# A change to a kernel

A Trainium2 kernel in raw Bass. Each change is traced through the code before it is run; then its result is given, and at the end why.

## The inputs

From the reference program:

~~~python
D_MODEL = 1024
BATCH = 1
SEQ = 256
DEPTH = 2
HEAD_DIM = 64
V_DIM = 2 * HEAD_DIM
ATTN_W = D_MODEL // 2
N_HEADS = ATTN_W // V_DIM
QK_W = N_HEADS * 2 * HEAD_DIM
CONV_W = D_MODEL // 2
CONV_K = 3
N_CONV_GROUPS = 8
D_FF = (((8 * D_MODEL) // 3 + 255) // 256) * 256
NUM_BUCKETS = 32
MAX_EXACT = NUM_BUCKETS // 2
MAX_DISTANCE = 128
Q_BLOCK = 128
NORM_EPS = 1e-6
SUBLN_EPS = 1e-5
COL_SIZES = (QK_W, QK_W, ATTN_W, CONV_W, CONV_W, CONV_W, D_MODEL, D_MODEL)
IN_COLS = sum(COL_SIZES)
kernel_name = "hybrid_diffattn_shortconv_macaron"
_drawn_inputs = setup_inputs
def setup_inputs(seed: int = 0) -> dict:
    key = jax.random.key(seed)
    ks = jax.random.split(key, 24)
    nrm = lambda k, shape, fan_in, s=1.0: jax.random.normal(k, shape, jnp.float32) * (s * fan_in ** -0.5)
    gain = lambda k, shape: 1.0 + 0.05 * jax.random.normal(k, shape, jnp.float32)
    return {
        "x": jax.random.normal(ks[0], (BATCH, SEQ, D_MODEL), jnp.float32),
        "norm_ffn1_g": gain(ks[1], (DEPTH, D_MODEL)),
        "ffn1_w_gate": nrm(ks[2], (DEPTH, D_MODEL, D_FF), D_MODEL),
        "ffn1_w_up": nrm(ks[3], (DEPTH, D_MODEL, D_FF), D_MODEL),
        "ffn1_w_down": nrm(ks[4], (DEPTH, D_FF, D_MODEL), D_FF),
        "norm_mix_g": gain(ks[5], (DEPTH, D_MODEL)),
        "w_in": nrm(ks[6], (DEPTH, D_MODEL, IN_COLS), D_MODEL),
        "lambda_q1": 0.1 * jax.random.normal(ks[7], (DEPTH, HEAD_DIM), jnp.float32),
        "lambda_k1": 0.1 * jax.random.normal(ks[8], (DEPTH, HEAD_DIM), jnp.float32),
        "lambda_q2": 0.1 * jax.random.normal(ks[9], (DEPTH, HEAD_DIM), jnp.float32),
        "lambda_k2": 0.1 * jax.random.normal(ks[10], (DEPTH, HEAD_DIM), jnp.float32),
        "subln_g": gain(ks[11], (DEPTH, V_DIM)),
        "rel_bias": 0.5 * jax.random.normal(ks[12], (NUM_BUCKETS, N_HEADS), jnp.float32),
        "conv_w": nrm(ks[13], (DEPTH, CONV_K, CONV_W), CONV_K),
        "w_branch_attn": nrm(ks[14], (DEPTH, ATTN_W, D_MODEL), ATTN_W),
        "w_branch_conv": nrm(ks[15], (DEPTH, CONV_W, D_MODEL), CONV_W),
        "w_out": nrm(ks[16], (DEPTH, D_MODEL, D_MODEL), D_MODEL),
        "norm_ffn2_g": gain(ks[17], (DEPTH, D_MODEL)),
        "ffn2_w_gate": nrm(ks[18], (DEPTH, D_MODEL, D_FF), D_MODEL),
        "ffn2_w_up": nrm(ks[19], (DEPTH, D_MODEL, D_FF), D_MODEL),
        "ffn2_w_down": nrm(ks[20], (DEPTH, D_FF, D_MODEL), D_FF),
        "final_g": gain(ks[21], (D_MODEL,)),
    }
def setup_inputs(seed=0):
    import zlib
    import numpy as np
    out = dict(_drawn_inputs(seed))
    spreads = {}
    factors = {'lambda_q2': 5.733}
    for name, (base, spread) in spreads.items():
        noise = np.random.default_rng([zlib.crc32(name.encode()), seed]).standard_normal(out[name].shape)
        drawn = base * np.exp(spread * noise) if base else spread * noise
        out[name] = __import__('jax').numpy.asarray(drawn.astype(out[name].dtype))
    for name, factor in factors.items():
        out[name] = (out[name] * factor).astype(out[name].dtype)
    return out
~~~

## The kernel

This version passes the check below. Parts that the changes do not touch are left out, as marked.

~~~python
import math
from contextlib import ExitStack, contextmanager
import numpy as np
import concourse.bass as bass
from concourse import mybir
F32 = mybir.dt.float32
F32R = mybir.dt.float32r
ACT = mybir.ActivationFunctionType
ALU = mybir.AluOpType
AX = mybir.AxisListType
P = 128
D_MODEL, SEQ, DEPTH = 1024, 256, 2
HEAD_DIM = 64
# ... lines 14 to 29 left out
PAIR = 2
COLS = PAIR * P
UK = 4
RING = 4
# ... lines 34 to 38 left out
DOWN_UNITS = -(-FT // UK)
DOWN_ITERS = KT // PAIR // 2
HALF = D_MODEL // 2
LAST_K = UK * COLS // HALF
LAST_UNITS = FT // LAST_K
LAST_COLS = HALF // 2
ACT_COLS = 448
QKV_ITERS = (2 * QK_W + ATTN_W) // (2 * COLS)
V_ITER = 2 * QK_W // (2 * COLS)
VK = UK * COLS // ATTN_W
CONV_T = CONV_W // P
HEAD_ITERS = N_HEADS
GATE_ITERS = IN_COLS // (2 * COLS) - QKV_ITERS - HEAD_ITERS
BRANCH_ITERS = KT // PAIR // 2
OUT_ITERS = KT // PAIR // 2
GK = UK * COLS // (2 * COLS)
GU_UNITS = KT // GK
# ... lines 56 to 81 left out
def at(t):
    return slice(t, t + PAIR) if isinstance(t, int) else bass.ds(t, PAIR)
# ... lines 84 to 86 left out
    def add(self, n=1):
        self.fixed += n
        return self.now
# ... lines 90 to 93 left out
def loop(eng, n, per, first=0):
    with eng.Fori(first, n) as i:
        before = {c: (c.fixed - first * step, c.moving) for c, step in per.items()}
        for c, step in per.items():
            c.fixed, c.moving = c.fixed - first * step, c.moving + i * step
# ... lines 99 to 103 left out
def wait(eng, *pairs):
    for _, value in pairs:
        if not isinstance(value, int):
            eng.compute_val(value)
    for sem, value in pairs:
        eng.wait_ge(sem, value)
def trunk(nc, x, norm_ffn1_g, ffn1_w_gate, ffn1_w_up, ffn1_w_down, norm_mix_g, w_in,
# ... lines 111 to 113 left out
    with ExitStack() as ctx:
# ... lines 115 to 118 left out
        def sem(name):
            return ctx.enter_context(nc.semaphore(name))
        raw = sb("raw", [RING, UK, COLS])
        w_hi = sb("w_hi", [RING, UK, COLS], F32R)
        w_lo = sb("w_lo", [RING, UK, COLS], F32R)
# ... lines 124 to 202 left out
        mixed = psum("mixed", [2, 2 * SEQ])
# ... lines 204 to 207 left out
        pv_ps = ps_d[:, SEQ:SEQ + QT * V_DIM].rearrange("p (t d) -> p t d", t=QT)
        msq_ps = ps_c[:, 0:SEQ]
        gain_ps = acc[1][:, 1, 0:KT]
        warm_ps = acc[1][:, 0, 0:P]
        turned_x = [ps_c, ps_d, score[:, 0, :], score[:, 1, :]]
        spread = side[0]
        loaded = [sem(f"loaded{s}") for s in range(RING)]
        x_loaded = [sem(f"x_loaded{b}") for b in range(2)]
        gain_loaded, pars_loaded, lam_loaded, table_loaded = (sem(n) for n in (
            "gain_loaded", "pars_loaded", "lam_loaded", "table_loaded"))
        bias_stored, bias_loaded, out_stored = sem("bias_stored"), sem("bias_loaded"), sem("out_stored")
        hi_split = sem("hi_split")
        hid_turned, hid_out = sem("hid_turned"), sem("hid_out")
        hid_back = [sem(f"hid_back{b}") for b in range(2)]
        lo_split = sem("lo_split")
        used = sem("used")
        acc_copied = sem("acc_copied")
        acc_summed = sem("acc_summed")
        gate_ready, silu_done, hid_ready, hid_hi, hid_lo = (sem(n) for n in (
            "gate_ready", "silu_done", "hid_ready", "hid_hi", "hid_lo"))
        x_new, squared, square_added, xg_ready, xm_hi, xm_lo = (sem(n) for n in (
            "x_new", "squared", "square_added", "xg_ready", "xm_hi", "xm_lo"))
        square_joined = sem("square_joined")
        msq_summed, msq_ready, inv_ready = (sem(n) for n in ("msq_summed", "msq_ready", "inv_ready"))
        scored, max_ready, exp_done, prob_ready, prob_turned, prob_copied = (sem(n) for n in (
            "scored", "max_ready", "exp_done", "prob_ready", "prob_turned", "prob_copied"))
        proj_ready = sem("proj_ready")
        rstd_masked, rstd_turned, v_summed = (sem(n) for n in ("rstd_masked", "rstd_turned", "v_summed"))
        pv_done, pv_read = sem("pv_done"), sem("pv_read")
        attn_squared, attn_rstd_ready = sem("attn_squared"), sem("attn_rstd_ready")
        conv_in_ready, conv_started = sem("conv_in_ready"), sem("conv_started")
        pars_ready, onehot_ready = (sem(n) for n in ("pars_ready", "onehot_ready"))
        last_block, gain_all_loaded = sem("last_block"), sem("gain_all_loaded")
        x_blocks, x_out = sem("x_blocks"), sem("x_out")
        x_back, x_kept, y_ready, y_squared, y_first_gained, first_ms_ready = (sem(n) for n in (
            "x_back", "x_kept", "y_ready", "y_squared", "y_first_gained", "first_ms_ready"))
        out_ms_ready, out_inv_ready, out_rstd_ready = (sem(n) for n in (
            "out_ms_ready", "out_inv_ready", "out_rstd_ready"))
        y_by_act, y_by_dve, gain_halved = sem("y_by_act"), sem("y_by_dve"), sem("gain_halved")
        attn_ms_ready, attn_inv_ready, attn_scaled, attn_turned, attn_gained, attn_hi = (sem(n) for n in (
            "attn_ms_ready", "attn_inv_ready", "attn_scaled", "attn_turned", "attn_gained", "attn_hi"))
        mix_lo, conv_ready, conv_hi = sem("mix_lo"), sem("conv_ready"), sem("conv_hi")
        gates_done, merged_ready, merged_hi, merged_lo = (sem(n) for n in (
            "gates_done", "merged_ready", "merged_hi", "merged_lo"))
        vec_step, act_step = sem("vec_step"), sem("act_step")
        ident_zeroed, ident_ready, ones_ready = sem("ident_zeroed"), sem("ident_ready"), sem("ones_ready")
        x_turned, lam_multiplied, lam_summed, lam_exped = (sem(n) for n in (
            "x_turned", "lam_multiplied", "lam_summed", "lam_exped"))
# ... lines 256 to 261 stand in the diff
        def wide(v):
            return v.unsqueeze(1).to_broadcast([P, PAIR, SEQ])
        def columns(v):
            return v.rearrange("(k p) -> p k", p=P)
        def tokens_last(v):
            return v.rearrange("p (a k t n) -> p k t a n", a=QUARTERS, k=PAIR, t=QT)
        def in_quarters(v):
            return v.rearrange("p k (t a n) -> p k t a n", t=QT, a=QUARTERS)
        def down_tiles(n):
            return FT - UK * (DOWN_UNITS - 1) if n < len(DOWN_ORDER) and DOWN_ORDER[n][1] == DOWN_UNITS - 1 else UK
        def cols_of(c):
            return slice(c * HALF, (c + 1) * HALF)
        block = ctx.enter_context(nc.Block())
        @block.sync
        def _(sp):
            split = Count(1)
            slot = [0]
            def load(src):
                s = slot[0] % RING
                middle = src.shape[1] // 2
                halves = src[:, 0:middle], src[:, middle:]
                for half in halves:
                    sp.lower_ap_dma(half)
                wait(sp, (lo_split, split.now))
                sp.dma_start(raw[:, s, 0:middle, :], halves[0]).then_inc(loaded[s], 16)
                sp.dma_start(raw[:, s, middle:2 * middle, :], halves[1]).then_inc(loaded[s], 16)
                split.add()
                slot[0] += 1
            def by_rows(v, n):
                return v.rearrange("p (k h) n -> p k (h n)", k=n)
            def gate_up_unit(wg, wu, l, col, u):
                s = slot[0] % RING
                to = by_rows(raw[:, s, :, :], GK)
                halves = [rows(w, l)[:, u * GK:(u + 1) * GK, bass.ds(col, COLS)] for w in (wg, wu)]
                for half in halves:
                    sp.lower_ap_dma(half)
                wait(sp, (lo_split, split.now))
                sp.dma_start(to[:, :, 0:COLS], halves[0]).then_inc(loaded[s], 16)
# ... lines 300 to 308 stand in the diff
                    for u in range(GU_UNITS):
                        gate_up_unit(wg, wu, l, i * COLS, u)
            def rows(w, l):
                return w[bass.ds(l, 1)].rearrange("o (k p) n -> p (o k) n", p=P)
            def full(w, l, col):
                for k in range(0, KT, UK):
                    load(rows(w, l)[:, k:k + UK, bass.ds(col, COLS)])
            def two_sets(l, wa, a, wb, b, in_turn=False):
                if not in_turn:
                    full(wa, l, a)
                    full(wb, l, b)
                    return
                for k in range(0, KT, UK):
                    load(rows(wa, l)[:, k:k + UK, bass.ds(a, COLS)])
                    load(rows(wb, l)[:, k:k + UK, bass.ds(b, COLS)])
            def values(w, l):
                for k in range(0, KT, VK):
                    s = slot[0] % RING
                    wait(sp, (lo_split, split.now))
                    for n in range(VK):
                        sp.dma_start(by_rows(raw[:, s, :, :], VK)[:, n:n + 1, :], rows(w, l)[
                            :, k + n:k + n + 1, 2 * QK_W:2 * QK_W + ATTN_W]).then_inc(loaded[s], 16)
                    split.add()
                    slot[0] += 1
            def last_down(w, l):
                for c in range(2):
                    for k in range(0, FT, LAST_K):
                        s = slot[0] % RING
                        wait(sp, (lo_split, split.now))
                        for n in range(LAST_K):
                            sp.dma_start(by_rows(raw[:, s, :, :], LAST_K)[:, n:n + 1, :], rows(w, l)[
                                :, k + n:k + n + 1, cols_of(c)]).then_inc(loaded[s], 16)
                        split.add()
                        slot[0] += 1
            def down(w, l, col, units=range(DOWN_UNITS)):
                for k in units:
                    load(rows(w, l)[:, k * UK:min((k + 1) * UK, FT), bass.ds(col, COLS)])
            def downs(w, l):
                for j, units in DOWN_FIRST:
                    down(w, l, j * COLS, units)
                for j in range(2, 2 * DOWN_ITERS):
                    down(w, l, j * COLS)
            def load_x(part_at, sem_at):
                sp.dma_start(x_tok[:, :, part_at],
                             x[0].rearrange("(t p) d -> p t d", p=P)[:, :, part_at]).then_inc(sem_at, 16)
            def first_units(u):
                if u == 0:
                    load_x(slice(COLS, 2 * COLS), x_loaded[0])
                if u == 1:
                    load_x(slice(2 * COLS, D_MODEL), x_loaded[1])
            load_x(slice(0, COLS), x_first)
            for l in range(DEPTH):
                gate_up(ffn1_w_gate, ffn1_w_up, l, None if l else first_units)
                downs(ffn1_w_down, l)
                two_sets(l, w_in, 0, w_in, COLS, in_turn=True)
                two_sets(l, w_in, 2 * COLS, w_in, 3 * COLS)
                values(w_in, l)
                with loop(sp, IN_COLS // (2 * COLS), {split: 4}, QKV_ITERS) as i:
                    two_sets(l, w_in, i * (2 * COLS), w_in, i * (2 * COLS) + COLS)
                with loop(sp, BRANCH_ITERS, {split: 4}) as i:
                    for w in (w_branch_attn, w_branch_conv):
                        for j in range(2):
                            load(rows(w, l)[:, :, bass.ds(i * (2 * COLS) + j * COLS, COLS)])
                for i in range(OUT_ITERS):
                    two_sets(l, w_out, i * (2 * COLS), w_out, i * (2 * COLS) + COLS, in_turn=i == 0)
# ... lines 374 to 378 left out
            for t in range(QT):
                sp.wait_ge(y_by_dve, t + 1)
                sp.dma_start(out[0, t * P:(t + 1) * P, ACT_COLS:], y_tok[:, t, ACT_COLS:]).then_inc(out_stored, 16)
            sp.wait_ge(out_stored, 16 * 2 * QT)
        @block.gpsimd
        def _(pool):
# ... lines 385 to 403 left out
            def shuffles(first=0):
                for k in range(first, GU_ITERS):
# ... lines 406 to 410 left out
            for n, v in enumerate((lambda_q1, lambda_k1, lambda_q2, lambda_k2)):
# ... lines 412 to 475 left out
        def _(act):
            split = Count()
# ... lines 478 to 488 left out
            slot = [0]
            units_done = Count(RING)
            def hi(tiles=UK):
                s = slot[0] % RING
                wait(act, (loaded[s], loads.now + 32), (used, split.now + 1))
                nc.scalar.copy(w_hi[:, s, 0:tiles, :], raw[:, s, 0:tiles, :]).then_inc(hi_split, 1)
                split.add()
                slot[0] += 1
                if slot[0] % RING == 0:
                    loads.add(32)
            def copy_acc(units):
# ... lines 500 to 502 left out
                nc.scalar.copy(acc_lo[s][:, :, :], acc[s][:, :, SEQ:2 * SEQ]).then_inc(acc_copied, 1)
                sets.add()
            def moving_x(t, moving):
# ... lines 506 to 513 left out
                nc.scalar.copy(xm[:, at(t), 0:SEQ], xg[:, at(t), :]).then_inc(xm_hi, 1)
            def rounded_x(t):
# ... lines 516 to 520 left out
                last.then_inc(xm_hi, 1)
# ... lines 522 to 541 left out
            def last_down():
                for u in range(LEAD, 2 * LAST_UNITS):
# ... lines 544 to 550 left out
                    if u - LAST_UNITS in range(XPAIRS):
                        q = u - LAST_UNITS
                        wait(act, (x_back, 16))
                        nc.scalar.copy(y_tok[:, :, q * COLS:(q + 1) * COLS].rearrange(
# ... lines 555 to 582 left out
                squares(2, 1, slice(HALF, HALF + LAST_COLS))
                squares(3, 1, slice(HALF + LAST_COLS, D_MODEL))
                root(1, 2, QT + 3)
                stored(1)
            def rounded(kt, b, moving=False):
# ... lines 588 to 592 left out
                nc.scalar.copy(in_quarters(hm[:, at(kt), 0:SEQ]), tokens_last(back[b])).then_inc(hid_hi, 1)
            def silu_of_set(*needs):
                units_done.add(GU_UNITS)
                wait(act, (used, units_done.now), (acc_summed, sets.now + ACCS), *needs)
                for t in range(QT):
                    nc.scalar.activation(silu[:, t, :], acc[sets.fixed % ACCS][:, t, 0:COLS], ACT.Silu,
                                         scale=rstd_tok[:, t:t + 1]).then_inc(silu_done, 1)
                sets.add()
            def first_gate_up():
# ... lines 602 to 610 left out
                for p in range(XPAIRS):
                    nc.scalar.copy(xt[:, at(p * PAIR), :].rearrange("p k n -> p (k n)"), turned_x[p]).then_inc(x_new, 1)
                hi()
            def places_rounded():
                act.wait_ge(places_loaded, 16)
                for n in range(2):
                    last = nc.scalar.copy(onehot_r[n * NUM_BUCKETS:(n + 1) * NUM_BUCKETS, :], onehot[0:NUM_BUCKETS, :])
                last.then_inc(onehot_ready, 1)
            def bias_copy():
                act.wait_ge(bias_spread, 1)
                nc.scalar.copy(head_rows[0:N_HEADS, :], spread[0:N_HEADS, 0:BIAS_LEN]).then_inc(bias_copied, 1)
            def ffn(first=False, last=False):
                if first:
                    first_gate_up()
                else:
                    for _ in range(GU_UNITS):
                        hi()
                hi()
                norm_root()
                hi()
                silu_of_set((rstd_turned, norm.now))
                hi()
                hi()
                if first:
                    places_rounded()
                def gate_up(kt, b, moving):
                    hi()
                    hi()
                    silu_of_set()
                    hi()
                    hi()
                    rounded(kt, b, moving)
                gate_up(0, 0, False)
                per = {split: 2 * GU_UNITS, loads: 64, sets: 2, units_done: 2 * GU_UNITS, hidden: 2,
                       backs[0]: 16, backs[1]: 16}
                with loop(act, (GU_ITERS - 1) // 2, per, 1) as i:
                    for n in range(2):
                        gate_up(i * (2 * PAIR) + (n - 1) * PAIR, 1 - n, True)
                silu_of_set()
                if first:
                    bias_copy()
                if last:
                    last_down()
                    return
                hi(down_tiles(LEAD))
                rounded((GU_ITERS - 2) * PAIR, 1)
                done = 0
                for n, (i, k) in enumerate(DOWN_ORDER):
                    if n:
                        hi(down_tiles(n + LEAD))
                    if n + LEAD == DOWN_HID:
                        rounded((GU_ITERS - 1) * PAIR, 0)
                    if k == DOWN_UNITS - 1:
                        copy_acc(n + 1 - done)
                        moving_x(i * PAIR, False)
                        done = n + 1
            act.dma_start(gain_rows[0:KT, :], norm_ffn1_g[0].rearrange("(k p) -> k p", p=P)) \
                .then_inc(gain_loaded, 16)
            act.wait_ge(ones_ready, 2)
            have_table(ACT.Silu)
            def pair_hi(p):
                act.wait_ge(x_turned, p + 1)
# ... lines 673 to 685 stand in the diff
            pair_hi(1)
            hi()
            pair_hi(2)
            pair_hi(3)
            pair.add(XPAIRS)
            for l in range(DEPTH):
                ffn(l == 0)
                two_sets(norm_root)
                two_sets()
                for _ in range(4):
                    hi()
                wait(act, (rstd_turned, norm.now))
                units_done.add(4)
                for t, done in enumerate(((v_summed, layers.now + 1), (used, units_done.now))):
                    wait(act, done)
                    nc.scalar.activation(v_tok[:, t, :], acc[(sets.fixed + t) % ACCS][:, 0, :], ACT.Copy,
                                         scale=rstd_tok[:, t:t + 1]).then_inc(acc_summed, 1)
                sets.add(QT)
                have_table(ACT.Exp)
                if l == 0:
                    act.wait_ge(lam_summed, 1)
                    nc.scalar.activation(lam_exp[:, :, :], lam_sum[:, :].rearrange("p (s l) -> p s l", s=2),
                                         ACT.Exp).then_inc(lam_exped, 1)
                with loop(act, HEAD_ITERS, {split: 4, loads: 32, sets: 2, units_done: 4, head: 1}) as h:
                    head.add()
                    hi()
                    hi()
                    wait(act, (max_ready, head.now))
                    for t, (a, b) in enumerate(((SEQ, KEYS), (0, SEQ))):
                        for s in range(2):
                            last = nc.scalar.activation(expo[:, s, a:b], logits[:, s, a:b], ACT.Exp,
                                                        bias=neg_max[:, t, s:s + 1],
                                                        accum_out=row_sum[:, t, s:s + 1])
                    last.then_inc(exp_done, 1)
                    copy_acc(2)
                    hi()
                    hi()
                    copy_acc(2)
                    wait(act, (prob_turned, head.now))
                    nc.scalar.copy(prob_t[:, :], prob_t_ps).then_inc(prob_copied, 1)
                    wait(act, (pv_done, head.now))
                    act.reg_mov(spare, 0)
                    nc.scalar.copy(attn[:, bass.ds(h, 1)].rearrange("p o t d -> p (o t) d"),
                                   pv_ps).then_inc(pv_read, 1)
                layers.add()
                hi()
                hi()
                copy_acc(2)
                wait(act, (pv_read, head.now + 1))
# ... lines 735 to 773 left out
                nc.scalar.copy(mix[:, 0:N_HEADS, 0:SEQ],
# ... lines 775 to 779 left out
                nc.scalar.copy(mix[:, N_HEADS:, 0:SEQ], conv).then_inc(conv_hi, 1)
# ... lines 781 to 784 left out
                with loop(act, BRANCH_ITERS, {split: 4, loads: 32, branch_pairs: 2}) as i:
# ... lines 786 to 790 left out
                    for j in range(2):
# ... lines 792 to 794 left out
                        nc.scalar.copy(merged[:, bass.ds(i * (2 * PAIR) + j * PAIR, PAIR), 0:SEQ],
# ... lines 796 to 806 left out
        def _(dve):
            split = Count()
# ... lines 809 to 820 left out
            slot = [0]
# ... lines 822 to 825 left out
            def lo(tiles=UK):
                s = slot[0] % RING
                wait(dve, (hi_split, split.now + 1))
                nc.vector.tensor_tensor(w_lo[:, s, 0:tiles, :], raw[:, s, 0:tiles, :], w_hi[:, s, 0:tiles, :],
                                        ALU.subtract).then_inc(lo_split, 1)
                split.add()
                slot[0] += 1
# ... lines 833 to 847 left out
            def moving_x(t, gains):
# ... lines 849 to 858 left out
                wait(dve, (xm_hi, pair.now))
# ... lines 860 to 892 left out
            def hid_of_set(b):
# ... lines 894 to 897 left out
                for t in range(QT):
                    wait(dve, (silu_done, QT * (silus.now - 1) + t + 1))
                    last = nc.vector.scalar_tensor_tensor(
                        out=hid_by_tile[:, :, t], in0=bank[:, t, COLS:].rearrange("p (k n) -> p k n", k=PAIR),
# ... lines 902 to 921 left out
            def last_down():
                stage = split.now - LEAD + RING
# ... lines 924 to 950 left out
                def root_step(t, row, sums):
                    ms, start, now, to = (v[:, t:t + 1] for v in (out_ms, out_inv, out_step, out_rstd))
# ... lines 953 to 957 left out
                    nc.vector.scalar_tensor_tensor(out=to, in0=now, scalar=-3.0, in1=start, op0=ALU.add,
# ... lines 959 to 963 left out
                first, second = slice(HALF, HALF + LAST_COLS), slice(HALF + LAST_COLS, D_MODEL)
# ... lines 965 to 969 left out
                scaled_by_rstd(0, slice(ACT_COLS, D_MODEL)).then_inc(y_by_dve, 1)
# ... lines 971 to 978 left out
                own(gained(1, first))
# ... lines 980 to 983 left out
                scaled_by_rstd(1, slice(ACT_COLS, HALF + LAST_COLS)).then_inc(y_by_dve, 1)
# ... lines 985 to 999 left out
            def ffn(g_next, new_layer=None, last=False, first=False):
                if first:
# ... lines 1002 to 1013 left out
                if first:
                    table_rounded()
                def gate_up(kt, b, moving):
                    lo()
                    lo()
                    hid_of_set(1 - b)
                    lo()
                    lo()
                    remainder(kt, b, moving)
                gate_up(0, 0, False)
                if last:
                    for n in range(1, GU_ITERS - 2):
                        gate_up(n * PAIR, n % 2, False)
                        if n <= XPAIRS:
                            turn_x(n - 1)
                    hid_of_set(0)
                    last_down()
                    return
                per = {split: 2 * GU_UNITS, sets: 2, silus: 2, hidden: 2, written: 32 * QUARTERS, step: 0}
                with loop(dve, (GU_ITERS - 1) // 2, per, 1) as i:
                    for n in range(2):
                        gate_up(i * (2 * PAIR) + (n - 1) * PAIR, 1 - n, True)
                hid_of_set(0)
                lo(down_tiles(LEAD))
                remainder((GU_ITERS - 2) * PAIR, 1)
                if first:
                    dve.wait_ge(lam_multiplied, 1)
                    nc.vector.tensor_reduce(lam_sum[:, :], lam_prod[:, :, :].rearrange(
                        "p s (l d) -> p (s l) d", l=DEPTH), AX.X, ALU.add).then_inc(lam_summed, 1)
                if new_layer is not None:
                    dve.wait_ge(pars_ready, DEPTH)
                    nc.vector.tensor_copy(cur[:, :], pars[:, new_layer, :])
                for n, (i, k) in enumerate(DOWN_ORDER):
                    if n:
                        lo(down_tiles(n + LEAD))
                    if n + LEAD == DOWN_HID:
                        remainder((GU_ITERS - 1) * PAIR, 0)
                    if k < DOWN_UNITS - 1:
                        continue
                    t = i * PAIR
                    x_at = xt[:, at(t), :]
                    summed = sum_acc()
                    nc.vector.scalar_tensor_tensor(out=x_at, in0=summed, scalar=0.5, in1=x_at, op0=ALU.mult,
                                                   op1=ALU.add).then_inc(x_new, 1)
                    moving_x(t, cur[:, g_next + t:g_next + t + PAIR])
                join_squares()
            dve.sem_inc(used, RING)
            dve.sem_inc(lo_split, RING)
            dve.sem_inc(acc_summed, ACCS)
# ... lines 1063 to 1073 stand in the diff
                        scalar=first_g[:, t:t + 1], in1=xm[:, t, 0:SEQ].bitcast(F32), op0=ALU.mult,
                        op1=ALU.subtract)
                last.then_inc(xm_lo, 1)
            def add_square(p):
                dve.wait_ge(squared, p + 1)
                dve.wait_ge(square_added, p)
                nc.vector.tensor_tensor(square_sum[:, :, :], square_sum[:, :, :], (square, *acc_lo)[p - 1][:, :, :],
                                        ALU.add).then_inc(square_added, 1)
            dve.wait_ge(gain_ready, 1)
            pair_lo(0)
            lo()
            pair_lo(1)
            lo()
            pair_lo(2)
            lo()
            pair_lo(3)
            pair.add(XPAIRS)
            for l in range(DEPTH):
                ffn(P_MIX, l, first=l == 0)
                def two_pairs(i, first):
                    lo()
                    lo()
                    if l == 0 and first:
                        dve.wait_ge(bias_stored, 16)
                    if first:
                        lo()
                    for j in range(2):
                        p_at = proj[:, at(i * (2 * PAIR) + j * PAIR), :]
                        summed = sum_acc()
                        if first and j == 0:
                            norm_start()
                            norm_rstd()
                        nc.vector.tensor_tensor(p_at, summed, wide(rstd[:, :]), ALU.mult).then_inc(proj_ready, 1)
                        if j == 0:
                            lo()
                            if not first:
                                lo()
                two_pairs(0, True)
                two_pairs(1, False)
                to_tokens()
                for _ in range(4):
                    lo()
                sets.add(QT)
                dve.wait_ge(bias_loaded, 32)
                with loop(dve, HEAD_ITERS, {split: 4, sets: 2, copies: 2, head: 1, step: HEAD_STEPS}) as h:
                    head.add()
                    b_at = bias[:, bass.ds(h, 1), :].to_broadcast([P, 2, KEYS])
                    dve.lower_ap(b_at)
                    wait(dve, (scored, head.now))
# ... lines 1123 to 1134 left out
                    for t, (a, b) in enumerate(((SEQ, KEYS), (0, SEQ))):
# ... lines 1136 to 1173 left out
                dve.sem_inc(attn_rstd_ready, 1)
# ... lines 1175 to 1196 left out
                with loop(dve, BRANCH_ITERS, {split: 4, sets: 4, branch_pairs: 2, gated: 2}) as i:
                    before = split.now - LEAD + RING
                    for g in range(2):
                        gated.add()
                        for j in range(2):
# ... lines 1202 to 1208 left out
                            if g == 0:
                                wait(dve, (lo_split, split.now + RING))
# ... lines 1211 to 1217 left out
                        branch_pairs.add()
                        m_at = merged[:, bass.ds(i * (2 * PAIR) + j * PAIR, PAIR), :]
                        for ap in (m_at[:, :, 0:SEQ], m_at[:, :, SEQ:2 * SEQ]):
                            dve.lower_ap(ap)
                        wait(dve, (merged_hi, branch_pairs.now))
                        nc.vector.tensor_tensor(m_at[:, :, SEQ:2 * SEQ], part[:, j * PAIR:(j + 1) * PAIR, :],
                                                m_at[:, :, 0:SEQ], ALU.subtract).then_inc(merged_lo, 1)
                for i in range(OUT_ITERS):
                    for j in range(2):
                        for _ in range((2 if i else 3 - 2 * j) - 1):
                            lo()
                        t = (2 * i + j) * PAIR
                        x_at = xt[:, at(t), :]
                        summed = sum_acc()
                        nc.vector.tensor_tensor(x_at, x_at, summed, ALU.add).then_inc(x_new, 1)
                        lo()
                        pair.add()
                        dve.sem_inc(xg_ready, 1)
                        wait(dve, (xm_hi, pair.now), (x_new, pair.now))
                        for k in range(PAIR):
                            last = nc.vector.scalar_tensor_tensor(
                                out=xm[:, t + k, SEQ:2 * SEQ], in0=xt[:, t + k, :],
                                scalar=cur[:, P_FFN2 + t + k:P_FFN2 + t + k + 1],
                                in1=xm[:, t + k, 0:SEQ].bitcast(F32), op0=ALU.mult, op1=ALU.subtract)
                        last.then_inc(xm_lo, 1)
                        wait(dve, (squared, pair.now))
                        nc.vector.tensor_tensor(square_sum[:, :, :], square_sum[:, :, :], square[:, :, :],
                                                ALU.add).then_inc(square_added, 1)
                join_squares()
                ffn(P_NEXT, last=l == DEPTH - 1)
        @block.tensor
        def _(pe):
            unit = Count()
            sets = Count()
            norm = Count()
            pairs = Count()
            hidden = Count()
            head = Count()
            layers = Count()
            mixes = Count()
            branch_pairs = Count()
            slot = [0]
            def by_rows(v, n):
                return v.rearrange("p (k h) n -> p k (h n)", k=n)
            def x_of(kt, t):
                return (xm[:, kt, a + t * P:a + (t + 1) * P] for a in (0, SEQ))
            def first_products(s, u, lo_x):
                wh = by_rows(w_hi[:, u, :, :], GK)
                for k in range(GK):
# ... lines 1267 to 1273 stand in the diff
            def first_remainders(s, u):
                wl = by_rows(w_lo[:, u, :, :], GK)
                wait(pe, (lo_split, u + 1 + RING))
                for t in range(QT):
                    for k in range(GK):
                        xh, _ = x_of(u * GK + k, t)
                        mm = nc.tensor.matmul(s[:, t, :], xh, wl[:, k], start=False, stop=(u, k) == (GU_UNITS - 1, GK - 1),
                                              skip_group_check=True)
                mm.then_inc(used, 1)
                unit.add()
                slot[0] += 1
            def gate_up_unit(s, u):
                r = slot[0] % RING
                wh, wl = by_rows(w_hi[:, r, :, :], GK), by_rows(w_lo[:, r, :, :], GK)
                wait(pe, (xm_lo, pairs.now - (XPAIRS - 1 - u)), (hi_split, unit.now + 1), (lo_split, unit.now + 1 + RING))
                for t in range(QT):
                    for k in range(GK):
                        xh, xl = x_of(u * GK + k, t)
                        nc.tensor.matmul(s[:, t, :], xh, wh[:, k], start=not u and not k, stop=False, skip_group_check=True)
                        nc.tensor.matmul(s[:, t, :], xl, wh[:, k], start=False, stop=False, skip_group_check=True)
                        mm = nc.tensor.matmul(s[:, t, :], xh, wl[:, k], start=False, stop=(u, k) == (GU_UNITS - 1, GK - 1),
                                              skip_group_check=True)
                mm.then_inc(used, 1)
                unit.add()
                slot[0] += 1
            def multiply(banks, x_tiles, first, last, *needs, halves=True):
                r = slot[0] % RING
                wait(pe, *needs, (hi_split, unit.now + 1), (lo_split, unit.now + 1 + RING))
                ends = len(x_tiles) - 1
                for k, x in enumerate(x_tiles):
                    for m in range(PAIR):
                        cols = slice(m * P, (m + 1) * P)
                        if halves:
                            nc.tensor.matmul(banks[:, m, :], w_hi[:, r, k, cols], x[:, 0:2 * SEQ],
                                             start=first and k == 0, stop=False, skip_group_check=True)
                        else:
                            for at_x in (0, SEQ):
                                nc.tensor.matmul(banks[:, m, 0:SEQ], w_hi[:, r, k, cols], x[:, at_x:at_x + SEQ],
                                                 start=first and k == 0 and at_x == 0, stop=False,
                                                 skip_group_check=True)
                    for m in range(PAIR):
                        cols = slice(m * P, (m + 1) * P)
                        mm = nc.tensor.matmul(banks[:, m, 0:SEQ], w_lo[:, r, k, cols], x[:, 0:SEQ],
                                              start=False, stop=last and k == ends, skip_group_check=True)
                mm.then_inc(used, 1)
                unit.add()
                slot[0] += 1
            def new_set(banks=None, ahead=ACCS):
# ... lines 1322 to 1325 left out
            def two_sets(tiles, made, count, in_turn=False, between=None, halves=True):
# ... lines 1327 to 1329 left out
                for j, n in order:
# ... lines 1331 to 1334 left out
                    multiply(banks[j], [tiles[:, n * UK + k, :] for k in range(UK)], n == 0, n == 1,
                             (made, count.now - (1 - n) * UK // PAIR), halves=halves)
# ... lines 1337 to 1351 left out
            def gate_up():
                s = new_set()
                for u in range(GU_UNITS):
                    gate_up_unit(s, u)
# ... lines 1356 to 1359 left out
            def last_down():
                def three(bank, r, u, t, width=slice(0, HALF), apart=False):
                    for k in range(LAST_K):
                        kt = u * LAST_K + k
                        wh, wl = (w[:, r, :, :].rearrange("p (k h) n -> p k (h n)", k=LAST_K)[:, k, width]
                                  for w in (w_hi, w_lo))
# ... lines 1366 to 1372 left out
                for c in range(2):
                    first, s = s, new_set()
                    apart = RING if c else 0
                    for u in range(LAST_UNITS):
                        r = slot[0] % RING
                        wait(pe, (hid_lo, hidden.now - (FT - (u + 1) * LAST_K) // PAIR), (hi_split, unit.now + 1),
# ... lines 1379 to 1383 left out
                        slot[0] += 1
                    if apart:
                        mm.then_inc(last_block, 1)
                        for u in range(LAST_UNITS - apart, LAST_UNITS - 1):
                            three(s[:, 1, :], (slot[0] + u - LAST_UNITS) % RING, u, 1)
                        u, r = LAST_UNITS - 1, (slot[0] - 1) % RING
                        three(s[:, 1, 0:LAST_COLS], r, u, 1, slice(0, LAST_COLS)).then_inc(last_block, 1)
                        wait(pe, (y_ready, QT))
                        three(first[:, 1, 0:LAST_COLS], r, u, 1, slice(LAST_COLS, HALF), True).then_inc(last_block, 1)
            def ffn(first=False, last=False):
                if first:
# ... lines 1395 to 1399 left out
                for u in range(GU_UNITS):
                    gate_up_unit(s, u)
                    if first and not u:
# ... lines 1403 to 1407 left out
                if first:
# ... lines 1409 to 1417 left out
                for j, n in DOWN_ORDER:
                    if n == 0:
                        banks[j] = new_set()
                    tiles = range(n * UK, min((n + 1) * UK, FT))
# ... lines 1422 to 1445 left out
            for l in range(DEPTH):
                ffn(l == 0)
                normed_sets(V_ITER)
                def first_unit():
                    multiply(new_set(), [xm[:, k, :] for k in range(UK)], True, False)
                def other_units():
                    multiply(acc[(sets.fixed - 1) % ACCS], [xm[:, k, :] for k in range(UK, KT)], False, True)
                    first_unit()
                    multiply(acc[(sets.fixed - 1) % ACCS], [xm[:, k, :] for k in range(UK, KT)], False, True)
                def values():
                    banks = [new_set()[:, 0, :], None]
                    for u in range(KT // VK):
                        r = slot[0] % RING
                        wait(pe, (hi_split, unit.now + 1), (lo_split, unit.now + 1 + RING))
                        for t in range(QT):
                            if banks[t] is None:
                                banks[t] = new_set()[:, 0, :]
                            for k in range(VK):
                                wh, wl = (w[:, r, :, :].rearrange("p (k h) n -> p k (h n)", k=VK)[:, k]
                                          for w in (w_hi, w_lo))
# ... lines 1466 to 1476 left out
                        slot[0] += 1
# ... lines 1478 to 1481 left out
                for h in range(HEAD_ITERS):
                    head.add()
                    for sm in range(2):
                        half = slice(sm * HEAD_DIM, (sm + 1) * HEAD_DIM)
                        q, k = proj[half, h, :], proj[half, N_HEADS + h, :]
# ... lines 1487 to 1515 left out
                with loop(pe, BRANCH_ITERS, {unit: 4, sets: 4}):
                    for n in range(2):
                        for j in range(2):
                            multiply(new_set(merge_sets[2 * n + j], len(merge_sets)), [mix[:, n * UK + k, :] for k in range(UK)], True, True,
# ... lines 1520 to 1543 left out
~~~

## The check

Each version is built for the chip and then run in the instruction-level simulator with its race detector on. The run must end, and the outputs must be finite and agree with the reference within bounds. A version can fail by a data race, a semaphore race, a deadlock, NaN or inf, wrong values, a read of memory that it has not written, or a refusal by the build. The simulator fills memory that was never written with NaN and refuses most reads of bytes that still belong to an earlier tile.

## Change 1, to the kernel above

~~~diff
--- before.py
+++ after.py
@@ -256,6 +256,7 @@
         gain_turned, gain_ready, table_cast = sem("gain_turned"), sem("gain_ready"), sem("table_cast")
         rows_stored, rows_loaded = sem("rows_stored"), sem("rows_loaded")
         x_first, places_loaded = sem("x_first"), sem("places_loaded")
+        k_loaded, x_tile_hi = sem("k_loaded"), sem("x_tile_hi")
         table_ready, bias_spread, bias_rows_ready = sem("table_ready"), sem("bias_spread"), sem("bias_rows_ready")
         bias_copied, lam_diffed = sem("bias_copied"), sem("lam_diffed")
         lam_ready, hi_half = sem("lam_ready"), sem("hi_half")
@@ -300,9 +301,19 @@
                 sp.dma_start(to[:, :, COLS:], halves[1]).then_inc(loaded[s], 16)
                 split.add()
                 slot[0] += 1
+            def unit_by_tiles(wg, wu, l):
+                to = by_rows(raw[:, 0, :, :], GK)
+                for k, done in enumerate((k_loaded, loaded[0])):
+                    sp.dma_start(to[:, k:k + 1, 0:COLS], rows(wg, l)[:, k:k + 1, 0:COLS]).then_inc(done, 16)
+                    sp.dma_start(to[:, k:k + 1, COLS:], rows(wu, l)[:, k:k + 1, 0:COLS]).then_inc(done, 16)
+                split.add()
+                slot[0] += 1
             def gate_up(wg, wu, l, first=None):
                 for u in range(GU_UNITS):
-                    gate_up_unit(wg, wu, l, 0, u)
+                    if first and not u:
+                        unit_by_tiles(wg, wu, l)
+                    else:
+                        gate_up_unit(wg, wu, l, 0, u)
                     if first:
                         first(u)
                 with loop(sp, GU_ITERS, {split: GU_UNITS}, 1) as i:
@@ -673,13 +684,18 @@
                 for k in range(PAIR):
                     last = nc.scalar.activation(xm[:, p * PAIR + k, 0:SEQ], turned_x[p][:, k * SEQ:(k + 1) * SEQ],
                                                 ACT.Copy, scale=first_g[:, p * PAIR + k:p * PAIR + k + 1])
-                last.then_inc(xm_hi, 1)
+                    if not p:
+                        last.then_inc(x_tile_hi, 1)
+                if p:
+                    last.then_inc(xm_hi, 1)
             squares = (square_sum, square, acc_lo[0], acc_lo[1])
             act.wait_ge(gain_ready, 1)
+            def first_half(half, came, done):
+                act.wait_ge(came, 32)
+                nc.scalar.copy(w_hi[:, 0, half, :], raw[:, 0, half, :]).then_inc(done, 1)
+            first_half(slice(0, UK // 2), k_loaded, hi_half)
             pair_hi(0)
-            act.wait_ge(loaded[0], 32)
-            for half, done in ((slice(0, UK // 2), hi_half), (slice(UK // 2, UK), hi_split)):
-                nc.scalar.copy(w_hi[:, 0, half, :], raw[:, 0, half, :]).then_inc(done, 1)
+            first_half(slice(UK // 2, UK), loaded[0], hi_split)
             split.add()
             slot[0] += 1
             hi()
@@ -1063,11 +1079,15 @@
             dve.sem_inc(pv_read, 1)
             dve.sem_inc(square_added, 1)
             dve.sem_inc(xg_ready, XPAIRS)
+            dve.sem_inc(xm_hi, 1)
             dve.wait_ge(gain_turned, 1)
             nc.vector.tensor_copy(first_g[:, :], gain_ps).then_inc(gain_ready, 1)
             def pair_lo(p):
-                dve.wait_ge(xm_hi, p + 1)
+                if p:
+                    dve.wait_ge(xm_hi, p + 1)
                 for k in range(PAIR):
+                    if not p:
+                        dve.wait_ge(x_tile_hi, k + 1)
                     t = p * PAIR + k
                     last = nc.vector.scalar_tensor_tensor(
                         out=xm[:, t, SEQ:2 * SEQ], in0=turned_x[p][:, k * SEQ:(k + 1) * SEQ],
@@ -1267,7 +1287,7 @@
                     if lo_x:
                         pe.wait_ge(xm_lo, u + 1)
                     else:
-                        wait(pe, (xm_hi, u + 1), (hi_split, u + 1) if u or k else (hi_half, 1))
+                        wait(pe, (xm_hi, u + 1) if u else (x_tile_hi, k + 1), (hi_split, u + 1) if u or k else (hi_half, 1))
                     for t in range(QT):
                         nc.tensor.matmul(s[:, t, :], tuple(x_of(u * GK + k, t))[lo_x], wh[:, k],
                                          start=not u and not k and not lo_x, stop=False, skip_group_check=True)
~~~

### Trace

1. The hunks, in order.
 - Semaphores `k_loaded` and `x_tile_hi` are declared.
 - SP: the first unit goes through `unit_by_tiles`, with four DMAs into `raw` slot 0, two on `k_loaded` and two on `loaded[0]`, and no `lo_split` wait.
 - ACT: `pair_hi(0)` increments `x_tile_hi` per tile instead of `xm_hi` once. The first half of the `w_hi` slot 0 copy moves before `pair_hi(0)` and waits on `k_loaded`.
 - DVE: `dve.sem_inc(xm_hi, 1)` is added. `pair_lo(0)` waits on `x_tile_hi` per tile, reading `turned_x[0]` (`ps_c`) and `xm`.
 - PE: `first_products` at u=0 waits on `x_tile_hi` at k+1.

2. Do the new DMAs fill the right bytes? GK = 4*256 // 512 = 2, so `by_rows(raw[:, 0], 2)` is [128, 2, 512]. Tile k=0 puts gate columns in UK row 0 and up columns in UK row 1. Tile k=1 fills rows 2 and 3. The ACT half `slice(0, UK // 2)` is rows 0:2, exactly tile 0, and `slice(2, 4)` is tile 1. The source rows k:k+1 of layer 0, columns 0:256, match the old `u * GK:(u + 1) * GK` at u=0, col=0. All four pieces are present.

3. Are the DMA counts sound? `k_loaded` receives 16 + 16 and is waited at 32, the full sum of both DMAs. `loaded[0]` also receives 32, as before. The next DMA on `loaded[0]` is unit 4, with `split.now` = 1 + 4 = 5. `lo_split` is raised by RING = 4 at the start and reaches 5 only after `lo` of slot 0. That `lo` waits for `hi_split` 1, which ACT increments after waiting for `loaded[0]` at 32. No second round can mix with the first, and later ACT waits keep their old values.

4. Does the dropped `wait(sp, (lo_split, 1))` matter? The value 1 was met by `dve.sem_inc(lo_split, RING)` alone, before any `lo` had run. It protected no earlier consumer of `raw` slot 0 in the printed code. `split.add()` and `slot[0] += 1` remain, so unit 1 uses slot 1 with threshold 2. This closes.

5. Does DVE `lo` on slot 0 see all of `raw` and `w_hi`? ACT waits `k_loaded` 32, copies the first half, runs `pair_hi(0)`, waits `loaded[0]` 32, then copies the second half with `hi_split`. The Trainium skill describes ScalarE's queue as strict FIFO. DVE waits for `hi_split` 1, so both DMA pairs lie behind that increment through ACT. The split order is unchanged, only wider apart.

6. Can `xm_hi` be met by the wrong increment? Previously pairs 0 to 3 gave 1, 2, 3, 4. Now DVE gives 1 and pairs 1 to 3 give 2, 3, 4. The added increment precedes DVE's `tensor_copy` that increments `gain_ready`, and ACT does `act.wait_ge(gain_ready, 1)` before any `pair_hi`. So the extra 1 is in place before ACT adds anything. PE at u=1 waits for 2, which needs pair 1, and DVE `pair_lo(1)` also waits for 2. Later uses see the same total of 4 after the start.

7. Is there a wait cycle? ACT waits for `k_loaded`, whose DMAs wait for nothing, then for `x_turned` 1 in `pair_hi(0)`, then `loaded[0]`. PE at u=0, k=0 waits for `x_tile_hi` 1 and `hi_half` 1. At k=1 it waits for `x_tile_hi` 2 and `hi_split` 1. ACT gives all four without needing a product of unit 0 in the printed lines. The interleaving of PE transposes with these products is in left-out lines, but its needs used to be the stronger `xm_hi` 1. No new cycle appears.

8. Does each early reader find its SBUF bytes? For k=0, DVE reads `xm[:, 0, 0:SEQ]`, written by the activation that raises `x_tile_hi` to 1. For k=1 it waits for 2. PE reads tile k at the same threshold. The SBUF bytes are ordered.

9. What of the PSUM bank that `pair_lo(0)` reads? `turned_x[0]` is `ps_c`, and a pair is read as `turned_x[p][:, k * SEQ:(k + 1) * SEQ]`. Two tiles of 256 fp32 are 1024 B each, 2048 B together. The copy `xt[:, at(p * PAIR), :]` flattened from `turned_x[p]` confirms a width of 512 fp32, one bank. So tiles 0 and 1 of pair 0 share a bank over all partitions.

10. Which engines are in that bank at once? ACT's k=0 activation reads columns 0:256 and raises `x_tile_hi` to 1. ACT's next instruction is the k=1 activation, reading columns 256:512 with no wait between. DVE has only its start-up increments and the gain copy before it, so it stands at `dve.wait_ge(x_tile_hi, 1)` and is released at that moment. Its `scalar_tensor_tensor` reads `turned_x[0]` columns 0:256. Before the change it waited for `xm_hi` 1, raised after both ACT reads.

11. Is a read against a read harmless? The Trainium skill's PSUM page says ScalarE and VectorE touching one bank and quadrant together raise a collision, reads against reads and disjoint columns included, and that colliding reads may return wrong data. The passing code respects it elsewhere: `hid_of_set` waits `silu_done` at t+1, and `bank[:, t, ...]` gives each t 512 columns, a bank of its own. Here the per-tile signal is finer than a bank. Nothing orders ACT's k=1 read against DVE's k=0 read.

12. Pairs 1 to 3 still signal `xm_hi` after both tiles and do not have this overlap. The semaphore and DMA changes close on their counts. The one fault found is the `ps_c` bank, met very early, with both engines released together on the ordinary schedule. The forecast is a PSUM bank conflict, with the remaining doubt being whether the checker reports two reads.

Verdict before the run: it fails with a data race (chance of passing: 20 in 100).

### Result

The version failed with a data race.

~~~text
PsumBankConflict: PSUM bank conflict (core 0): DVE READ(mixed) and the earlier Activation READ(mixed) both use PSUM bank 6, partitions 0-31, and nothing orders them: the earlier instruction is Activation instruction #5 and engine DVE is only synchronized with Activation instructions through #4.
Prior Instruction I-1334 : ACT Activation out=[dt.float32r@xm_set+512:[[4096, 128], [1, 256]]] in=[dt.float32@mixed_set+256:[[1024, 128], [1, 256]], 0, dt.float32@first_g_set+1:[[8, 128], [1, 1]], 0] func=ActivationFunctionType.Copy  update:S[x_tile_hi]++1
Current Instruction I-3086 : DVE TensorScalarPtr wait:S[x_tile_hi]>=1 out=[dt.float32r@xm_set+256:[[4096, 128], [1, 256]]] in=[dt.float32@mixed_set:[[1024, 128], [1, 256]], dt.float32@first_g_set:[[8, 128], [1, 1]], dt.float32@xm_set:[[4096, 128], [1, 256]]] op0=AluOpType.mult reverse0=False op1=AluOpType.subtract reverse1=False apply_transpose=False is_tensor_scalar_addr=False is_scalar_tensor_tensor=True is_tensor_tensor_scan=False negate_second_output=False 
~~~

## Trying a fix

Step 10 found this fault. The message's DVE read waits only for `x_tile_hi` 1, so it is synchronized through Activation #4; Activation #5, the k=1 read at `mixed_set+256`, stays unordered in bank 6. DVE must wait for `x_tile_hi` at `PAIR`; PE may keep its per-tile waits.

~~~diff
--- before.py
+++ after.py
@@ -1086,7 +1086,7 @@
                 if p:
                     dve.wait_ge(xm_hi, p + 1)
+                else:
+                    dve.wait_ge(x_tile_hi, PAIR)
                 for k in range(PAIR):
-                    if not p:
-                        dve.wait_ge(x_tile_hi, k + 1)
                     t = p * PAIR + k
                     last = nc.vector.scalar_tensor_tensor(
~~~

Count 2 of `x_tile_hi` arrives with the second activation, so both ACT reads of bank 6 precede either DVE read, as `xm_hi` 1 once ensured. ACT raises it without waiting for DVE's `pair_lo`, so no cycle forms. PE reads only SBUF tiles here and keeps the early k=0 start. The added `xm_hi` increment stays ordered before ACT's. The remaining doubt is a left-out user of `xm_hi` or of the bank. Chance of passing: 90 in 100.

The patched version passed the check.

The run confirms that `x_tile_hi` at `PAIR` closes the conflict and that the rest of the change passes with it; no chip ran the patched version. The patch cures the fault. It gives up only DVE's start on tile 0 of pair 0 beside ACT's read of tile 1, an overlap that the shared bank forbids. PE keeps its per-tile waits. `pair_lo` for pairs 1 to 3 waits on `xm_hi`, raised after both activations, and needs no mending.

## Why change 1 failed

The deciding rule is that ScalarE and VectorE must not access one PSUM bank and quadrant at once, reads and disjoint columns included. It comes from the Trainium skill's PSUM page. Before the change, `xm_hi` rose only after both activations of a pair. A chip is exposed too: the page reports a hardware error, and mostly wrong data, where such reads overlap in time (not run here).

The trace in hindsight. Steps 9 to 11 decided it, and they hold. The result settles the doubt in step 12: the checker reports two reads of one bank. Step 7 rested partly on left-out PE lines between the products. The patched version keeps this change's DMAs, `k_loaded`, `x_tile_hi` and the added `xm_hi` increment, and its pass agrees with steps 2 to 8 in the simulator.

To carry over. When a completion signal between two engines that access PSUM is split into finer pieces, check whether two pieces of the PSUM operand lie in one bank and quadrant. If they do, the two engines' accesses there must still be ordered, reads against reads included, for example by making the second engine wait for the first engine's last access.
